# Two-layer conditioned trunk with forgetting attention, state-space mixing and gated feed-forward

A Trainium2 kernel in Tile, and a series of changes to it. Each change is traced through the code, then its result is given.

The kernel runs two layers over 512 tokens of width 1024, keeping the residual `xT` in SBUF. Most large products split each operand into a rounded `hi` part and a remainder `lo` in F32R, and add three matmuls per 128-row step into one PSUM bank. A `Weave` object counts estimated PE time in `W.t` and steps side generators such as `attention`, `ssm_quarter` and `finish` between the matmuls of the main jobs, and PE keeps that traced order. ACT, DVE and GpSimd split operands and do the elementwise work, and ACT and DVE evacuate PSUM. Tile generates the waits and hands out slots per tag: eleven `quad`, four `tmp`, three `wraw`, three `wpair`, four `g` banks and two each of `m` and `s`.

## The inputs

The reference program's inputs, by name, type and shape:

~~~text
x: float32 [1, 512, 1024]
c: float32 [1, 1024]
w_ada: float32 [2, 1024, 6144]
b_ada: float32 [2, 6144]
g_pre_mix: float32 [2, 1024]
g_post_mix: float32 [2, 1024]
g_pre_ffn: float32 [2, 1024]
g_post_ffn: float32 [2, 1024]
w_in: float32 [2, 1024, 4104]
lam_re: float32 [2, 32, 64]
lam_im: float32 [2, 32, 64]
log_dt: float32 [2, 32]
b_re: float32 [2, 32, 64, 16]
b_im: float32 [2, 32, 64, 16]
c_re: float32 [2, 32, 16, 64]
c_im: float32 [2, 32, 16, 64]
d_skip: float32 [2, 512]
w_glu: float32 [2, 512, 512]
b_glu: float32 [2, 512]
b_f: float32 [2, 8]
w_pa: float32 [2, 512, 1024]
w_pb: float32 [2, 512, 1024]
w_o: float32 [2, 1024, 1024]
w_ffn_gate: float32 [2, 1024, 2816]
w_ffn_up: float32 [2, 1024, 2816]
w_ffn_down: float32 [2, 2816, 1024]
~~~

## The kernel

This version passes the check below. Parts that the changes do not touch are left out, as marked.

~~~python
import contextlib
import numpy as np
import concourse.bacc as bacc
import concourse.bass as bass
import concourse.tile as tile
from concourse import mybir
from concourse.bass_utils import run_bass_kernel_spmd
from concourse.masks import make_causal_mask, make_identity
F32 = mybir.dt.float32
F32R = mybir.dt.float32r
BF16 = mybir.dt.bfloat16
I32 = mybir.dt.int32
AF = mybir.ActivationFunctionType
ALU = mybir.AluOpType
PSUM = bass.MemoryType.PSUM
L, S, D, FF = 2, 512, 1024, 2816
KT = D // 128
FT = FF // 128
H = 8
NP = 16
ROUND = 12582912.0
VB_ADA, VG1, VG2, VG3, VG4, VBG, VBF, VD = 0, 48, 56, 64, 72, 80, 84, 85
NV = 89
class Weave:
    def __init__(self, tc):
        self.tc = tc
        self.t = 0.0
        self.side = []
    def add(self, gen, delay=0.0, lift=0):
        self.side.append([self.t + delay, gen, lift])
    def step(self, e):
        try:
            with self.tc.high_priority(offset=e[2]) if e[2] else contextlib.nullcontext():
                e[0] = self.t + next(e[1])
        except StopIteration:
            self.side.remove(e)
    def poll(self):
        for e in list(self.side):
            if e[0] <= self.t:
                self.step(e)
    def wait(self, cond):
        while not cond():
            e = min(self.side, key=lambda e: e[0])
            self.t = max(self.t, e[0])
            self.step(e)
# ... lines 46 to 58 left out
def trunk(tc, a, out, dbg=None):
    nc = tc.nc
    v, g, sc, te = nc.vector, nc.gpsimd, nc.scalar, nc.tensor
    W = Weave(tc)
    def mm(o, lhsT, rhs, **kw):
        te.matmul(o, lhsT, rhs, **kw)
        n = rhs.free_size()
        if kw.get("tile_position", (0, 0))[1]:
            W.t += 0.025
        else:
            W.t += n / 2400 * (1 if rhs.dtype != F32 else 2 if kw.get("is_transpose") else 4)
    with contextlib.ExitStack() as ctx:
        ctx.enter_context(tc.manual_schedule(engines={mybir.EngineType.PE}))
        cp = ctx.enter_context(tc.tile_pool(name="cp", bufs=1))
        wp = ctx.enter_context(tc.tile_pool(name="wp", bufs=2))
        bp = ctx.enter_context(tc.tile_pool(name="bp", bufs=1))
        qp = ctx.enter_context(tc.tile_pool(name="qp", bufs=11))
        tp = ctx.enter_context(tc.tile_pool(name="tp", bufs=4))
        sp = ctx.enter_context(tc.tile_pool(name="sp", bufs=4))
        pg = ctx.enter_context(tc.tile_pool(name="pg", bufs=4, space=PSUM))
        ps = ctx.enter_context(tc.tile_pool(name="ps", bufs=2, space=PSUM))
        def slot(i, dt=F32, name="b", shape=(128, 4, 512)):
            return bp.tile(list(shape), dt, tag=f"slot{i}", name=name)
        def quad(shape=(128, 2, 512), dt=F32, name="p"):
            return qp.tile(list(shape), dt, tag="quad", name=name)
        def tmp(shape=(128, 512), dt=F32, name="t"):
            return tp.tile(list(shape), dt, tag="tmp", name=name)
        def ch(name="c"):
            return tp.tile([128, 2, 256], F32, tag="ch", name=name, bufs=4)
        def half(name="f"):
            return tp.tile([128, 256], F32, tag="half", name=name, bufs=3)
        def gps(name="gp"):
            return pg.tile([128, 512], F32, tag="g", name=name)
        def mps(name="mp"):
            return ps.tile([128, 512], F32, tag="m", name=name)
        def aps(name="ap"):
            return ps.tile([128, 512], F32, tag="s", name=name)
        xT = cp.tile([128, KT, S], F32, name="xT")
        vec = cp.tile([128, L, NV], F32, name="vec")
        lam = cp.tile([128, 3, L * NP], F32, name="lam")
        cc = cp.tile([128, KT], F32, name="cc")
# ... lines 100 to 103 left out
        nc.sync.dma_start(vec, a["vec"])
        ident = cp.tile([128, 128], F32, name="ident")
        make_identity(nc, ident)
        identb = cp.tile([128, 128], BF16, name="identb")
        make_identity(nc, identb)
        maskb = cp.tile([128, 128], BF16, name="maskb")
        make_causal_mask(nc, maskb, 1e30)
        ones = cp.tile([128, 32], F32, name="ones")
        g.memset(ones, 1.0)
        eye4 = cp.tile([128, 128], F32, name="eye4")
        g.memset(eye4, 0.0)
        for j in range(4):
            g.tensor_copy(eye4[32 * j:32 * j + 32, 0:32], ident[32 * j:32 * j + 32, 32 * j:32 * j + 32])
        cond = cp.tile([128, KT], F32, name="cond")
        sc.activation(cond, cc, AF.Silu)
        mod = cp.tile([128, L, 48], F32, name="mod")
        modg = cp.tile([128, L, 4, 8], F32, name="modg")
        hbg = cp.tile([128, L, 4], F32, name="hbg")
        v.tensor_scalar(hbg, vec[:, :, VBG:VBG + 4], 0.5, None, ALU.mult)
        have = set()
        def derive(l, m, c0, c1):
            sl = mod[:, l, 8 * m + c0:8 * m + c1]
            def gv(at):
                return vec[:, l, at + c0:at + c1]
            if m == 1:
# ... lines 129 to 135 left out
            if c1 == KT:
                have.add((l, m))
        def ada_first(q):
            p = mps("adap")
            for kh in range(2):
                w = slot(4 + (2 * q + kh) % 6, name="aw0", shape=(128, 4, 4, 128))
                nc.sync.dma_start(w, a["w_ada0"][q, kh])
                wv = w.rearrange("p k m (j i) -> p k j m i", j=4)
                for k in range(4):
                    kt = 4 * kh + k
                    for j in range(4):
                        mm(p[32 * j:32 * j + 32, 0:128], cond[:, kt:kt + 1].to_broadcast([128, 32]),
                           wv[:, k, j], start=(kt == 0), stop=(kt == KT - 1), tile_position=(0, 32 * j))
            tr = tmp([128, 2, 2, 32], name="adat")
            v.transpose(tr.rearrange("p a b c -> p (a b c)"), p[:, 0:128])
            for m in range(2):
                c0, c1 = 2 * q, 2 * q + 2
                v.tensor_tensor(mod[:, 0, 8 * m + c0:8 * m + c1], tr[:, m, :, 0],
                                vec[:, 0, 8 * m + c0:8 * m + c1], ALU.add)
                derive(0, m, c0, c1)
        def ada_later(ns, pace):
            for n in ns:
                l, m = divmod(n, 6)
                for hf in range(2):
                    acc = sp.tile([128, 512], F32, tag="acc", name="acc", bufs=1)
                    for q in range(4):
                        w = wp.tile([128, 1024], F32, tag="wraw", name="aw", bufs=3)
# ... lines 163 to 183 left out
        def unit(src, n=1024, at=None, lo_eng=None, pin=False):
            raw = wp.tile([128, 1024], F32, tag="wraw", name="wraw", bufs=3)
            nc.sync.dma_start(raw[:, 0:n], src)
            if at is None:
                w = wp.tile([128, 2, 1024], F32R, tag="wpair", name="wpair", bufs=3)
                at = w[:, 0], w[:, 1]
            hi, lo = (x[:, 0:n] for x in at)
            i = sc.copy(hi, raw[:, 0:n])
            j = (lo_eng or v).tensor_tensor(lo, raw[:, 0:n], hi.bitcast(F32), ALU.subtract)
            if pin:
                tc.keep_in_program_order(i)
                tc.keep_in_program_order(j)
            return hi, lo
        def at_quads():
            return quad([128, 1024], F32R, "khi"), quad([128, 1024], F32R, "klo")
        def at_slot(i):
            t = slot(i, F32R, "kept", (128, 2, 1024))
            return t[:, 0], t[:, 1]
        ALL = slice(0, 512)
        HALF = (slice(0, 256), slice(256, 512))
        def gemm(p, w, xs, kts, off=0, first=True, last=True, cs=ALL):
            hi, lo = w
            n = len(kts)
            for i, kt in enumerate(kts):
                c = off + 128 * i
                xh, xl = (x[:, cs] for x in xs(kt))
                mm(p[:, cs], hi[:, c:c + 128], xh, start=(first and i == 0), stop=False)
                mm(p[:, cs], hi[:, c:c + 128], xl, start=False, stop=False)
                mm(p[:, cs], lo[:, c:c + 128], xh, start=False, stop=(last and i == n - 1))
                if cs is ALL or i % 2:
                    W.poll()
        def split_x(hi, lo, src):
            sc.copy(hi, src)
            v.tensor_tensor(lo, src, hi.bitcast(F32), ALU.subtract)
        def kpair(ts):
            return lambda kt: (ts[0][kt // 4][:, kt % 4], ts[1][kt // 4][:, kt % 4])
        def rms_sums(sqs, n):
            nt = n // 128
            p = mps("ssp")
            for t in range(nt):
                for i, sq in enumerate(sqs):
                    mm(p[:, t:t + 1], sq[:, 128 * t:128 * t + 128], ones[:, 0:1],
                       start=(i == 0), stop=(i == len(sqs) - 1))
                    W.t += 0.2
            m, y, t1, t2 = (sp.tile([128, nt], F32, tag=x, name=x, bufs=2) for x in ("nm", "ny", "nt", "nu"))
            yi = sp.tile([128, nt], I32, tag="nyi", name="nyi", bufs=2)
            v.tensor_scalar(m, p[:, 0:nt], 1.0 / D, 1e-6, ALU.mult, ALU.add)
            v.tensor_scalar(yi, m.bitcast(I32), 1, None, ALU.arith_shift_right)
            v.tensor_scalar(yi, yi, -1, 0x5f3759df, ALU.mult, ALU.add)
            g0 = yi.bitcast(F32)
            v.tensor_tensor(t1, g0, g0, ALU.mult)
            v.tensor_tensor(t1, t1, m, ALU.mult)
            v.scalar_tensor_tensor(t2, t1, -10.0 / 3, t1, ALU.add, ALU.mult)
            v.scalar_tensor_tensor(y, t2, 5.0, g0, ALU.add, ALU.mult)
            v.scalar_tensor_tensor(t1, y, 0.375 * 0.375, y, ALU.mult, ALU.mult)
            v.tensor_tensor(t1, t1, m, ALU.mult)
            v.scalar_tensor_tensor(y, t1, -3.0, y, ALU.add, ALU.mult)
            f = -0.5 * 0.375
            return y, f
        def rms_bcast(yf, n):
            y, f = yf
            q = mps("rbp")
            for t in range(n // 128):
                mm(q[:, 128 * t:128 * t + 128], y[:, t:t + 1].to_broadcast([128, 128]), ident,
                   start=True, stop=True)
            rb = half("rb") if n == 256 else tmp(name="rb")
            sc.mul(rb, q[:, 0:n], f)
            return rb
        def add_sq(acc, src, k, e=None):
            n = src.shape[-1]
            if k == 0:
                sc.activation(acc, src, AF.Square)
            else:
                t = half("sqt") if n == 256 else tmp(name="sqt")
                sc.activation(t, src, AF.Square)
                (e or g).tensor_tensor(acc, acc, t, ALU.add)
        def new_h(r):
            t = [slot(i, F32R, "h") for i in r]
            return [t[0], t[2]], [t[1], t[3]]
        def h_pair(l, which, hs, rb, j, cs):
            gi, si = (0, 0) if which == 0 else (2, 24)
            n = cs.stop - cs.start
            if n > 256:
                w = [tmp([128, n], name="hw") for _ in range(2)]
                for i in range(2):
                    v.tensor_tensor(w[i], xT[:, 2 * j + i, cs], rb, ALU.mult)
            else:
                t = ch("hw")
                w = [t[:, 0], t[:, 1]]
                v.tensor_tensor(t, xT[:, 2 * j:2 * j + 2, cs], rb.unsqueeze(1).to_broadcast([128, 2, n]), ALU.mult)
            hi, lo = (x[j // 2][:, 2 * (j % 2):2 * (j % 2) + 2, cs] for x in hs)
            for i in range(2):
                k = 2 * j + i
                v.tensor_scalar(w[i], w[i], modg[:, l, gi, k:k + 1], mod[:, l, si + k:si + k + 1],
                                ALU.mult, ALU.add)
            if n > 256:
                for i in range(2):
                    sc.copy(hi[:, i], w[i])
                    ins = v.tensor_tensor(lo[:, i], w[i], hi[:, i].bitcast(F32), ALU.subtract)
                return ins.ins
            else:
                sc.copy(hi, t)
                v.tensor_tensor(lo, t, hi.bitcast(F32), ALU.subtract)
        class Next:
            def __init__(self, r):
                self.r, self.hs, self.made = r, None, [0, 0]
            def ready(self, hf, j=4):
                W.wait(lambda: self.made[hf] >= j)
        def finish(l, which, ys, acc, hf, nxt):
            cs = HALF[hf]
            last = (l, which) == (L - 1, 1)
            with tc.high_priority(offset=300):
                yf = rms_sums([acc[:, cs]], 256)
            yield 3.0
            rb = rms_bcast(yf, 256)
            rb2 = rb.unsqueeze(1).to_broadcast([128, 2, 256])
            if not last:
                sq = ch("sq")
            for j in range(4):
                t = ys[j // 2][:, 2 * (j % 2):2 * (j % 2) + 2, cs]
                xs = xT[:, 2 * j:2 * j + 2, cs]
                (g if j % 2 else v).tensor_tensor(t, t, rb2, ALU.mult)
                v.tensor_tensor(xs, xs, t, ALU.add)
                if last:
                    (nc.sync, nc.scalar)[j % 2].dma_start(out[:, 2 * j:2 * j + 2, cs], xs)
# ... lines 309 to 316 left out
            v.tensor_tensor(sq[:, 0], sq[:, 0], sq[:, 1], ALU.add)
            yield WAIT["f"]
            with tc.high_priority(offset=300):
                yf = rms_sums([sq[:, 0]], 256)
            yield 3.0
            rb = rms_bcast(yf, 256)
            if nxt.hs is None:
                nxt.hs = new_h(nxt.r)
            nl, nw = (l, 1) if which == 0 else (l + 1, 0)
            need = {(nl, 3 * nw), (nl, 3 * nw + 1)}
            while not need <= have:
                yield 1.0
            for j in range(4):
                h_pair(nl, nw, nxt.hs, rb, j, cs)
                nxt.made[hf] = j + 1
                yield 1.9
        def y_tile(l, which, ys, acc, p, m, k, cs):
            gi = 1 if which == 0 else 3
            if which:
                o = ys[m // 4][:, m % 4, cs]
                v.tensor_tensor(o, p[:, cs], o, ALU.add)
                add_sq(acc[:, cs], o, k, v if cs is not ALL else None)
                sc.activation(o, o, AF.Copy, scale=modg[:, l, gi, m:m + 1])
                return
            sc.activation(ys[m // 4][:, m % 4, cs], p[:, cs], AF.Copy, scale=modg[:, l, gi, m:m + 1])
            add_sq(acc[:, cs], p[:, cs], k, v if k > 5 else None)
        def small(name):
            return cp.tile([128, L * NP], F32, name=name)
        bank = []
        def sm():
            t, n = bank
            bank[1] = n + 1
            return t[n % 64 // 32][:, n % 32]
        def TT(x, y, op):
            o = sm()
            v.tensor_tensor(o, x, y, op)
            return o
        def TS(x, s1, op0, s2=None, op1=None):
            o = sm()
            if op1 is None:
                v.tensor_scalar(o, x, s1, None, op0)
            else:
                v.tensor_scalar(o, x, s1, s2, op0, op1)
            return o
        def STT(x, s, y, op0, op1):
            o = sm()
            v.scalar_tensor_tensor(o, x, s, y, op0, op1)
            return o
        def rnd(x, scale):
            k = TS(x, scale, ALU.mult)
            k = TS(k, ROUND, ALU.add)
            return TS(k, ROUND, ALU.subtract)
        def expf(x):
            x = TS(x, -87.0, ALU.max, 88.0, ALU.min)
            k = rnd(x, 1.4426950408889634)
            r = STT(k, -0.693359375, x, ALU.mult, ALU.add)
            r = STT(k, 2.12194440e-4, r, ALU.mult, ALU.add)
            cf = [1.0, 1.0 / 2, 1.0 / 6, 1.0 / 24, 1.0 / 120, 1.0 / 720, 1.0 / 5040]
            p = TS(r, cf[6], ALU.mult)
            for c in cf[5::-1]:
                p = STT(p, c, r, ALU.add, ALU.mult)
            p = TS(p, 1.0, ALU.add)
            k = TS(k, 127.0, ALU.add, 8388608.0, ALU.mult)
            ki = sm().bitcast(I32)
            v.tensor_copy(ki, k)
            return TT(p, ki.bitcast(F32), ALU.mult)
        def cmul(xr, xi, yr, yi):
            re = TT(TT(xr, yr, ALU.mult), TT(xi, yi, ALU.mult), ALU.subtract)
            im = TT(TT(xr, yi, ALU.mult), TT(xi, yr, ALU.mult), ALU.add)
            return re, im
        def unitize(xr, xi):
            n = TT(TT(xr, xr, ALU.mult), TT(xi, xi, ALU.mult), ALU.add)
            f = TS(n, -0.5, ALU.mult, 1.5, ALU.add)
            return TT(xr, f, ALU.mult), TT(xi, f, ALU.mult)
        rho4 = small("rho4")
        f0 = [small("f0r"), small("f0i")]
        lpw = [cp.tile([128, L * NP, 3], F32, name=f"lpw{i}") for i in range(2)]
        lpn = [cp.tile([128, L * NP, 3], F32, name=f"lpn{i}") for i in range(2)]
        lpd = [cp.tile([128, L * NP, 4], F32, name=f"lpd{i}") for i in range(2)]
        head = cp.tile([128, 2, L * NP, 8], F32, name="head")
        phs = [[small(f"ph{k}{i}") for i in range(2)] for k in range(4)]
        def ssm_small():
# ... lines 399 to 414 left out
            m = STT(j, -4.0, k, ALU.mult, ALU.add)
            ma = STT(m, -1.0, m, ALU.mult, ALU.max)
            cq = held[:, 3]
            sq = held[:, 4]
            v.tensor_scalar(cq, ma, -1.0, 1.0, ALU.mult, ALU.add)
            t = TS(ma, -1.0, ALU.mult, 2.0, ALU.add)
            v.tensor_tensor(sq, t, m, ALU.mult)
            e = held[:, 5]
            v.tensor_copy(e, expf(ar))
            p = TS(z, 1.0 / 362880, ALU.mult)
            for c in (-1.0 / 5040, 1.0 / 120, -1.0 / 6):
                p = STT(p, c, z, ALU.add, ALU.mult)
            s0 = STT(p, 1.0, rr, ALU.add, ALU.mult)
# ... lines 428 to 432 left out
            c1 = [held[:, 6], held[:, 7]]
            v.tensor_copy(c1[0], cr)
            v.tensor_copy(c1[1], ci)
            lp = [[lpd[i][:, :, 3 - k] for i in range(2)] for k in range(4)]
            for i in range(2):
                v.tensor_tensor(lp[0][i], e, c1[i], ALU.mult)
            for k, (x, y) in ((1, (0, 0)), (2, (1, 0)), (3, (1, 1))):
# ... lines 440 to 443 left out
                for i in range(2):
                    v.tensor_copy(lpw[i][:, :, k], lp[k][i])
                    v.tensor_scalar(lpn[i][:, :, k], lp[k][i], -1.0, None, ALU.mult)
            n = TT(TT(lre, lre, ALU.mult), TT(lam[:, 1], lam[:, 1], ALU.mult), ALU.add)
            inv = sm()
            v.reciprocal(inv, n)
            gr = TT(lre, inv, ALU.mult)
# ... lines 451 to 477 left out
        def ssm_quarter(l, q, st):
            ps4 = slice(NP * l + 4 * q, NP * l + 4 * q + 4)
            C = quad([128, 1024], name="C")
# ... lines 481 to 485 left out
            def halves(tile, k0, k1):
                for h in range(2):
                    yield slice(64 * h, 64 * h + 64), tile[64 * h:64 * h + 64, :, k0:k1, h, :]
# ... lines 489 to 502 left out
            B = quad([128, 2, 4, 4, 2, 16], name="B")
# ... lines 504 to 514 left out
            G = quad([128, 2, 4, 4, 2, 16], name="G")
# ... lines 516 to 521 left out
            T = quad([128, 2, 4, 128], name="T")
# ... lines 523 to 534 left out
            M = quad([128, 2, 4, 128], name="M")
# ... lines 536 to 549 left out
            U = st["U"]
            S_ = []
# ... lines 552 to 602 left out
        def u_chunks(st, un, u_slot):
            U = slot(u_slot, name="U", shape=(128, NP, 128))
            for q in range(4):
                p = mps("utp")
                for j in range(4):
                    mm(p[:, 128 * j:128 * j + 128], un[:, 4 * q + j].rearrange("p a b -> p (a b)"),
                       ident, is_transpose=True, start=True, stop=True)
                sc.copy(U[:, 4 * q:4 * q + 4].rearrange("p a b -> p (a b)"), p)
                if q < 3:
                    yield 0.4
            yield 0.8
            st["U"] = U
        jobs = []
        def job(cost, n, prep, body):
            jobs.append((cost, (n, n) if isinstance(n, int) else n, prep, body))
        def tok_part(p, w, hx, q, lhs_cols):
            for kk in range(2):
                kt = 2 * q + kk
                wh, wl = (x[:, 512 * kk:512 * kk + 512] for x in w)
                for t in range(4):
                    xh, xl = (lhs_cols(x, t) for x in hx(kt))
                    mm(p[t], xh, wh, start=(kt == 0), stop=False)
                    mm(p[t], xh, wl, start=False, stop=False)
                    mm(p[t], xl, wh, start=False, stop=(kt == KT - 1))
                    if t % 2:
                        W.poll()
        def tok_jobs(src, st, lhs_cols, evac):
            box = []
            def body(q, w):
                if q == 0:
                    box.extend(gps("tokp") for _ in range(4))
                tok_part(box, w, st["hx"], q, lhs_cols)
                if q == 3:
                    evac(box)
            for q in range(4):
                job(5.2, 1, lambda q=q: unit(src[q]), lambda w, q=q: body(q, w))
        def chunk_cols(x, j):
            return x.rearrange("p (c j) -> p j c", j=4)[:, j]
        def u_done(st, R, p):
            un = slot(R[7], name="un", shape=(128, NP, 4, 32))
            for j in range(4):
                sc.copy(un[:, :, j], p[j].rearrange("p (a b) -> p a b", b=32))
            W.add(u_chunks(st, un, R[8]), 1.0)
        def qk_evac(st, m, p, cs):
            if m < 4:
                sc.activation(st["q"][:, m, cs], p[:, cs], AF.Copy, scale=-0.125)
            else:
                sc.copy(st["k"][:, m - 4, cs], p[:, cs])
        def qk_src(l, m):
            return a["w_q"][l, m] if m < 4 else a["w_k"][l, m - 4]
        def start_ssm(l, R, st):
            st["z"] = slot(R[9], name="z")
            st["nz"] = 0
            W.add(ssm_quarter(l, 0, st))
        def forget(l, st, fw):
            p = gps("fp")
            for kt in range(KT):
                xh, xl = st["hx"](kt)
                mm(p, fw[:, kt], xh, start=(kt == 0), stop=False)
                mm(p, fw[:, kt], xl, start=False, stop=(kt == KT - 1))
            fa, fb, fc = (tmp([8, 512], name=n) for n in ("fa", "fb", "fc"))
            sc.activation(fb, p[32:40, :], AF.Identity, bias=vec[32:40, l, VBF:VBF + 1])
            v.tensor_tensor(fa, p[0:8, :], fb, ALU.add)
            v.scalar_tensor_tensor(fb, fa, -1.0, fa, ALU.mult, ALU.max)
            sc.activation(fb, fb, AF.Exp, scale=-1.0)
            sc.activation(fb, fb, AF.Ln, bias=1.0)
            v.tensor_scalar(fa, fa, 0.0, None, ALU.min)
            v.tensor_tensor(fa, fa, fb, ALU.subtract)
            v.tensor_tensor_scan(fc, ones[0:8, 0:1].to_broadcast([8, 512]), fa, 0.0, ALU.mult, ALU.add)
            st["cum"] = tc.dram_tile([8, 512], F32, name=f"cumd{l}")
            nc.sync.dma_start(st["cum"], fc)
        def f_weights(l):
            fraw = sp.tile([128, KT, 8], F32, tag="fraw", name="fraw", bufs=1)
            nc.sync.dma_start(fraw, a["w_f"][l])
            fw = wp.tile([128, KT, 128], F32R, tag="wraw", name="fw", bufs=3)
            g.memset(fw.bitcast(F32), 0.0)
            sc.copy(fw[:, :, 0:8], fraw)
            v.tensor_tensor(fw[:, :, 32:40], fraw, fw[:, :, 0:8].bitcast(F32), ALU.subtract)
            return fw
        def attention(st):
            qs, ks, vs = st["q"], st["k"], st["v"]
            ah = st["ah"] = []
            cbs = {}
            def decay(hp):
                cb = cbs[hp] = [tmp(name="cb") for _ in range(2)]
                for e in range(2):
                    nc.sync.dma_start(cb[e], st["cum"][2 * hp + e:2 * hp + e + 1, :].to_broadcast([128, 512]))
            qk_of = {}
            def split_heads(hp):
                qq, kk = quad(dt=F32R, name="qq"), quad(dt=F32R, name="kk")
                hl = quad(dt=F32R, name="kh")
                kh, kl = hl[:, 0], hl[:, 1]
                sc.copy(kh, ks[:, hp])
                v.tensor_tensor(kl, ks[:, hp], kh.bitcast(F32), ALU.subtract)
                for e in range(2):
                    own, other = (slice(64 * x, 64 * x + 64) for x in (e, 1 - e))
                    sc.copy(qq[own, e], qs[own, hp])
                    v.tensor_tensor(qq[other, e], qs[own, hp], qq[own, e].bitcast(F32), ALU.subtract)
                    sc.copy(kk[own, e], kh[own].bitcast(F32))
                    g.tensor_copy(kk[other, e], kh[own])
                qk_of[hp] = qq, kk, kl
            def scores(hp, i):
                n = 128 * (i + 1)
                cb = cbs[hp]
                qq, kk, kl = qk_of[hp]
                sx = quad(name="sx")
                ss = [aps("sps") for _ in range(2)]
                w, cs = max(n, 256), slice(128 * i, 128 * i + 128)
                for e in range(2):
                    own = slice(64 * e, 64 * e + 64)
                    mm(ss[e][:, 0:w], qq[:, e, cs], kk[:, e, 0:w], start=True, stop=False)
                    mm(ss[e][:, 0:w], qq[own, e, cs], kl[own, 0:w], start=False, stop=False)
                for e in range(2):
                    s = ss[e]
                    mm(s[:, n - 128:n], identb, maskb, start=False, stop=True)
                    mn, rs, rr = (sp.tile([128, 1], F32, tag=t, name=t) for t in ("mn", "rs", "rr"))
                    v.tensor_tensor_reduce(sx[:, e, 0:n], s[:, 0:n], cb[e][:, 0:n], 1.0, 3.0e38,
                                           ALU.add, ALU.min, mn)
                    sc.activation(sx[:, e, 0:n], sx[:, e, 0:n], AF.Exp, scale=-1.0, bias=mn, accum_out=rs)
                    v.reciprocal(rr, rs)
                    g.tensor_scalar(sx[:, e, 0:n], sx[:, e, 0:n], rr, 0.0, ALU.mult, ALU.add)
                return sx
            def turn(i, sx):
                n = 128 * (i + 1)
                pt = quad(name="pt")
                for e in range(2):
                    tps = mps("tps")
                    for j in range(i + 1):
                        mm(tps[:, 128 * j:128 * j + 128], sx[:, e, 128 * j:128 * j + 128], ident,
                           is_transpose=True, start=True, stop=True)
                    sc.copy(pt[:, e, 0:n], tps[:, 0:n])
                return pt
            def output(hp, i, pt):
                if i == 0:
                    ah.append(quad(dt=F32R, name="ah"))
                o = gps("ops")
                for j in range(i + 1):
                    for e in range(2):
                        h = 2 * hp + e
                        mm(o[64 * e:64 * e + 64, 0:128], vs[:, j, 64 * h:64 * h + 64],
                           pt[:, e, 128 * j:128 * j + 128], start=(j == 0), stop=(j == i),
                           tile_position=(0, 64 * e))
                cs = slice(128 * i, 128 * i + 128)
                split_x(ah[hp][:, 0, cs], ah[hp][:, 1, cs], o[:, 0:128])
            todo = [(hp, i) for hp in range(H // 2) for i in range(4)]
            todo.reverse()
            ts, os_ = [], []
            free = W.t
            coming = None
            decay(0)
            split_heads(0)
            yield 4.0
            while todo or ts or os_:
                now = W.t
                deep = 2 if "pa" in st else 1
                if coming and (deep > 1 or todo[-1][0] == coming == 1):
                    decay(coming)
                    split_heads(coming)
                    free, coming = max(free, now + WAIT["h"]), None
                if os_ and os_[0][0] <= now and "glu" in st:
                    _, b, pt = os_.pop(0)
                    output(*b, pt)
                elif ts and ts[0][0] <= now and len(os_) < deep:
                    _, b, sx = ts.pop(0)
                    pt = turn(b[1], sx)
                    os_.append((W.t + WAIT["o"], b, pt))
                elif todo and todo[-1][0] in qk_of and free <= now and len(ts) < 2:
                    b = todo.pop()
                    sx = scores(*b)
                    ts.append((W.t + WAIT["t"] + 0.4 * b[1], b, sx))
                    free = W.t + WAIT["s"]
                    if b[1] >= 2 and b[0] < 3 and b[0] + 1 not in qk_of:
                        coming = b[0] + 1
                else:
                    due = [x[0] for x in os_[:1]] + [x[0] for x in ts[:1] if len(os_) < deep]
                    if todo and len(ts) < 2:
                        due.append(free)
                    yield max(min(due) - now, 0.2) if due else 0.2
            st["att"] = True
        def mix_jobs(l, R, st, done, nxt):
            for m in range(done, 8):
                def body(w, m=m):
                    p = gps("qkp")
                    gemm(p, w, st["hx"], range(KT))
                    qk_evac(st, m, p, ALL)
                job(5.2, 1, lambda m=m: unit(qk_src(l, m)), body)
            def v_evac(p):
                st["v"] = slot(R[6], name="v")
                for t in range(4):
                    sc.copy(st["v"][:, t], p[t])
            tok_jobs(a["w_v"][l], st, lambda x, t: x[:, 128 * t:128 * t + 128], v_evac)
            job(3.5, 0, lambda: f_weights(l), lambda fw: forget(l, st, fw))
            ma = []
            def ga_body(w, m):
                if m == 0:
                    t = slot(R[7], name="ma")
                    ma.extend(t[:, i] for i in range(4))
                if m >= 4:
                    ma.append(tp.tile([128, 512], F32, tag="ch", name="ma", bufs=4))
                p = gps("gap")
                gemm(p, w, st["hx"], range(KT))
                sc.activation(ma[m], p, AF.Tanh, scale=0.5)
            for m in range(KT):
                job(5.2, 1, lambda m=m: unit(a["w_ga"][l, m]), lambda w, m=m: ga_body(w, m))
            yh, yl = [], []
            def glu(ws):
                z = st["z"]
                zh, zl = ([x[:, i] for x in [quad(dt=F32R, name=n) for _ in range(2)] for i in range(2)]
                          for n in ("zh", "zl"))
                p = [gps("glup") for _ in range(4)]
                for kt in range(4):
                    W.wait(lambda: st["nz"] > kt)
                    split_x(zh[kt], zl[kt], z[:, kt])
                W.add(attention(st))
                for kt in range(4):
                    for m in range(4):
                        gemm(p[m], [x[:, 512 * (m % 2) + 128 * kt:] for x in ws[m // 2]],
                             lambda _: (zh[kt], zl[kt]), [kt], first=(kt == 0), last=(kt == 3))
                    W.poll()
                for x, n in ((yh, "yh"), (yl, "yl")):
                    x.extend(t[:, i] for t in [quad(dt=F32R, name=n) for _ in range(2)] for i in range(2))
                for m in range(4):
                    t = tmp(name="glu")
                    sc.activation(t, p[m], AF.Tanh, bias=hbg[:, l, m:m + 1], scale=0.5)
                    v.scalar_tensor_tensor(t, t, 1.0, z[:, m], ALU.add, ALU.mult)
                    sc.mul(yh[m], t, 0.5)
                    v.scalar_tensor_tensor(yl[m], t, 0.5, yh[m].bitcast(F32), ALU.mult, ALU.subtract)
                st["glu"] = True
            job(10.4, 2, lambda: [unit(a["w_glu"][l, i]) for i in range(2)], glu)
            def pa_body(w, m0):
                for i in range(2):
                    p = gps("pap")
                    gemm(p, w, lambda kt: (yh[kt], yl[kt]), range(4), off=512 * i)
                    o = ma[m0 + i]
                    v.scalar_tensor_tensor(o, o, 1.0, p, ALU.add, ALU.mult)
                if m0 == 6:
                    st["pa"] = True
            sgs = []
            def gb_body(w, m):
                if m % 4 == 0:
                    t = slot(R[8 + m // 4], name="sg")
                    sgs.extend(t[:, i] for i in range(4))
                p = gps("gbp")
                gemm(p, w, st["hx"], range(KT))
                sc.activation(sgs[m], p, AF.Tanh, scale=0.5)
            for m in range(KT):
                job(5.2, 1, lambda m=m: unit(a["w_gb"][l, m]), lambda w, m=m: gb_body(w, m))
                if m == 0:
                    for i in range(4):
                        job(5.2, 1, lambda i=i: unit(a["w_pa"][l, i]), lambda w, i=i: pa_body(w, 2 * i))
            ms = []
            def pb_body(w, m0):
                W.wait(lambda: "att" in st)
                if m0 == 0:
# ... lines 857 to 871 left out
            def wo_end(p, hf, m, k, end):
                y_tile(l, 0, o_st["y"], o_st["acc"], p, m, k, HALF[hf])
                if end:
                    W.add(finish(l, 0, o_st["y"], o_st["acc"], hf, nxt), WAIT["y"])
# ... lines 876 to 893 left out
            def wo_unit(m):
                return unit(a["w_o"][l, m], at=at_slot(R[{0: 6, 2: 8, 5: 7, 6: 9}[m]]) if m in (0, 2, 5, 6) else at_quads(),
                            lo_eng=g if m in (1, 3) else v)
# ... lines 897 to 899 left out
            for k, m in enumerate((1, 0, 5, 3, 2, 6, 4, 7)):
                job(2.6, 0, None, lambda _, k=k, m=m: wo_body(None, 1, m, k, k == 7))
        def ffn_jobs(l, R, prev, nxt):
            act = {}
            def hx(kt):
                return kpair(prev.hs)(kt)
            def new_act(f):
# ... lines 907 to 910 left out
                if n % 2 == 0:
                    t = slot(R[n // 2], F32R, "act", (128, 2, 2, 512))
                    act[f], act[f + 1] = t[:, 0], t[:, 1]
            def silu(pa, cs):
                t = tmp([128, cs.stop - cs.start], name="sil")
                sc.activation(t, pa[:, cs], AF.Silu)
                return t
            def joined(f, t, pb, cs):
                t2 = tmp([128, cs.stop - cs.start], name="actf")
                v.tensor_tensor(t2, t, pb[:, cs], ALU.mult)
                split_x(act[f][:, 0, cs], act[f][:, 1, cs], t2)
# ... lines 922 to 946 left out
            def kept_one(f, ws, hf):
                if hf == 0:
                    kept[f] = ws
                    if f == 4:
                        new_act(f)
                one(f, kept[f], HALF[hf])
            def gu(f, at):
                return [unit(a[w][l, f], at=at[i]() if at[i] else None, lo_eng=(g, v)[i])
                        for i, w in enumerate(("w_gate", "w_up"))]
            def in_r(i):
                return lambda: at_slot(R[i])
# ... lines 958 to 972 left out
            def up(w, f):
                new_act(f)
                p = gps("upp")
                gemm(p, w, hx, range(KT))
                joined(f, box.pop(f), p, ALL)
            d_st = {}
            def ax(kt):
                return act[kt][:, 0], act[kt][:, 1]
            def d_unit(m, k0, k1, at=None):
                return unit(a["w_down"][l, m, :, 128 * k0:128 * k1], 128 * (k1 - k0), at=at)
            def down_first(w, m):
# ... lines 984 to 1022 left out
        def first_jobs(l, R, prev, st):
# ... lines 1024 to 1038 left out
            def body(w, hf, m):
                if (hf, m) == (0, 4):
                    st["k"] = slot(R[5], name="k")
                if hf == 0:
                    kept[m] = w
                p = gps("qkp")
                gemm(p, kept[m], st["hx"], range(KT), cs=HALF[hf])
                qk_evac(st, m, p, HALF[hf])
            def w_unit(m):
                return unit(qk_src(l, m), at=at_slot(R[m]) if m > 5 else None if m == 2 else at_quads(), lo_eng=g)
            for hf in range(2):
                job(10.4, ((1, 0), (0, 1))[hf], None if hf else lambda: [w_unit(m) for m in range(4)],
                    lambda ws, hf=hf: first4(ws, hf))
                for m in range(4, 8):
                    job(2.6, 0, None if hf else lambda m=m: w_unit(m), lambda w, hf=hf, m=m: body(w, hf, m))
            job(0.0, 0, None, lambda _: start_ssm(l, R, st))
            tok_jobs(a["w_u"][l], st, chunk_cols, lambda p: u_done(st, R, p))
        WARM = [34]
        SSMQ = 0
        WAIT = {"h": 6.0, "y": 2.0, "f": 7.5, "b": 9.0, "g": 2.0, "x": 12.0, "z": 1.8, "s": 4.2, "t": 3.2, "o": 2.2}
        R = list(range(10))
        st = {}
        p = gps("warm")
        for _ in range(WARM[0]):
            mm(p[:, 0:128], ident, ident, start=True, stop=True)
        acc = [tmp(name="sq") for _ in range(2)]
        for k in range(KT):
            e = k % 2
            t = acc[e] if k < 2 else tmp(name="sqt")
            if e and k < 7:
                v.tensor_tensor(t, xT[:, k], xT[:, k], ALU.mult)
            else:
                sc.activation(t, xT[:, k], AF.Square)
            if k >= 2:
                v.tensor_tensor(acc[e], acc[e], t, ALU.add)
        v.tensor_tensor(acc[0], acc[0], acc[1], ALU.add)
        yf = rms_sums(acc[0:1], 512)
        ada_first(0)
        rb = rms_bcast(yf, 512)
        hs = new_h(R[0:4])
        st["hx"] = kpair(hs)
        pu = [gps("tokp") for _ in range(4)]
        for q in range(4):
            ins = h_pair(0, 0, hs, rb, q, ALL)
            if q == SSMQ:
                with tc.issue_after(ins):
                    ssm_small()
            w = unit(a["w_u"][0, q], lo_eng=g)
            if q < 3:
                ada_first(q + 1)
            tok_part(pu, w, st["hx"], q, chunk_cols)
        u_done(st, R, pu)
        start_ssm(0, R, st)
        st["q"], st["k"] = slot(R[4], name="q"), slot(R[5], name="k")
        done = 0
        for l in range(L):
            if l:
                st = {"hx": lambda kt, n=nxt: kpair(n.hs)(kt)}
                first_jobs(l, R, nxt, st)
                done = 8
            nxt = Next(R[6:10])
            mix_jobs(l, R, st, done, nxt)
            prev, nxt = nxt, Next(R[6:10])
            ffn_jobs(l, R, prev, nxt)
            R = R[6:10] + R[0:6]
        W.run(jobs)
        W.wait(lambda: not W.side)
def pack(inp):
    f = {k: np.asarray(x) for k, x in inp.items()}
    o = {}
    def tiles(w):
        l, k, m = w.shape
        w = w.reshape(l, k // 128, 128, m // 128, 128).transpose(0, 3, 2, 1, 4)
        return np.ascontiguousarray(w.reshape(l, m // 128, 128, k))
    def pairs(w):
        t = tiles(w)
        l, m, p, k = t.shape
        t = t.reshape(l, m // 2, 2, p, k).transpose(0, 1, 3, 2, 4)
        return np.ascontiguousarray(t.reshape(l, m // 2, p, 2 * k))
    def wide(w):
        w = w.reshape(L, 4, 2, 128, 512).transpose(0, 1, 3, 2, 4)
        return np.ascontiguousarray(w.reshape(L, 4, 128, 1024))
# ... lines 1121 to 1142 left out
    vec = np.zeros((128, L, NV), np.float32)
    def cols(at, w):
        n = w.shape[1] // 128
        vec[:, :, at:at + n] = w.reshape(L, n, 128).transpose(2, 0, 1)
# ... lines 1147 to 1155 left out
    def gs(w):
        w = w.reshape((L, NP, 2, 64) + w.shape[3:])
        w = np.moveaxis(w, (2, 3), (0, 1))
        return w.reshape((128,) + w.shape[2:])
# ... lines 1160 to 1166 left out
def kernel(**inputs):
# ... lines 1168 to 1170 left out
    for name, arr in packed.items():
        arrays[f"in_{name}_dram"] = arr
        args[name] = nc.dram_tensor(f"in_{name}_dram", arr.shape, mybir.dt.from_np(arr.dtype),
                                    kind="ExternalInput").ap()
    out = nc.dram_tensor("out_0_dram", (128, KT, S), F32, kind="ExternalOutput").ap()
# ... lines 1176 to 1181 left out
~~~

## The check

Each version is built for the chip and then run in the instruction-level simulator with its race detector on. The run must end, and the outputs must be finite and agree with the reference within bounds. A version can fail by a data race (a PSUM bank conflict among them), a semaphore race, a deadlock, NaN or inf, wrong values, a read of memory that it has not written, or a refusal by the build. The simulator fills memory that was never written with NaN and refuses most reads of bytes that still belong to an earlier tile. Tile gives a tile its slot at its first write; tiles of one tag take their slots in the order in which the code first writes them, while other ready work may be reordered; a deadlock over slots is found when the kernel is built.

## Change 1, to the kernel above

~~~diff
--- before.py
+++ after.py
@@ -63,7 +63,7 @@
     def mm(o, lhsT, rhs, **kw):
         te.matmul(o, lhsT, rhs, **kw)
         n = rhs.free_size()
-        if kw.get("tile_position", (0, 0))[1]:
+        if any(kw.get("tile_position", (0, 0))):
             W.t += 0.025
         else:
             W.t += n / 2400 * (1 if rhs.dtype != F32 else 2 if kw.get("is_transpose") else 4)
@@ -278,9 +278,9 @@
                                 ALU.mult, ALU.add)
             if n > 256:
                 for i in range(2):
-                    sc.copy(hi[:, i], w[i])
+                    ic = sc.copy(hi[:, i], w[i])
                     ins = v.tensor_tensor(lo[:, i], w[i], hi[:, i].bitcast(F32), ALU.subtract)
-                return ins.ins
+                return ins.ins, ic.ins
             else:
                 sc.copy(hi, t)
                 v.tensor_tensor(lo, t, hi.bitcast(F32), ALU.subtract)
@@ -421,6 +421,7 @@
             v.tensor_tensor(sq, t, m, ALU.mult)
             e = held[:, 5]
             v.tensor_copy(e, expf(ar))
+            yield
             p = TS(z, 1.0 / 362880, ALU.mult)
             for c in (-1.0 / 5040, 1.0 / 120, -1.0 / 6):
                 p = STT(p, c, z, ALU.add, ALU.mult)
@@ -433,6 +434,7 @@
             c1 = [held[:, 6], held[:, 7]]
             v.tensor_copy(c1[0], cr)
             v.tensor_copy(c1[1], ci)
+            yield
             lp = [[lpd[i][:, :, 3 - k] for i in range(2)] for k in range(4)]
             for i in range(2):
                 v.tensor_tensor(lp[0][i], e, c1[i], ALU.mult)
@@ -444,6 +446,7 @@
                 for i in range(2):
                     v.tensor_copy(lpw[i][:, :, k], lp[k][i])
                     v.tensor_scalar(lpn[i][:, :, k], lp[k][i], -1.0, None, ALU.mult)
+            yield
             n = TT(TT(lre, lre, ALU.mult), TT(lam[:, 1], lam[:, 1], ALU.mult), ALU.add)
             inv = sm()
             v.reciprocal(inv, n)
@@ -615,8 +618,8 @@
         jobs = []
         def job(cost, n, prep, body):
             jobs.append((cost, (n, n) if isinstance(n, int) else n, prep, body))
-        def tok_part(p, w, hx, q, lhs_cols):
-            for kk in range(2):
+        def tok_part(p, w, hx, q, lhs_cols, ks=(0, 1)):
+            for kk in ks:
                 kt = 2 * q + kk
                 wh, wl = (x[:, 512 * kk:512 * kk + 512] for x in w)
                 for t in range(4):
@@ -653,7 +656,7 @@
         def start_ssm(l, R, st):
             st["z"] = slot(R[9], name="z")
             st["nz"] = 0
-            W.add(ssm_quarter(l, 0, st))
+            W.add(ssm_quarter(l, 0, st), SSMD if l == 0 else 0.0)
         def forget(l, st, fw):
             p = gps("fp")
             for kt in range(KT):
@@ -709,9 +712,11 @@
                 ss = [aps("sps") for _ in range(2)]
                 w, cs = max(n, 256), slice(128 * i, 128 * i + 128)
                 for e in range(2):
+                    mm(ss[e][:, 0:w], qq[:, e, cs], kk[:, e, 0:w], start=True, stop=False)
+                for e in range(2):
                     own = slice(64 * e, 64 * e + 64)
-                    mm(ss[e][:, 0:w], qq[:, e, cs], kk[:, e, 0:w], start=True, stop=False)
-                    mm(ss[e][:, 0:w], qq[own, e, cs], kl[own, 0:w], start=False, stop=False)
+                    mm(ss[e][:, 0:w], qq[own, e, cs], kl[own, 0:w], start=False, stop=False,
+                       tile_position=(64 * e, 0))
                 for e in range(2):
                     s = ss[e]
                     mm(s[:, n - 128:n], identb, maskb, start=False, stop=True)
@@ -780,12 +785,16 @@
                     yield max(min(due) - now, 0.2) if due else 0.2
             st["att"] = True
         def mix_jobs(l, R, st, done, nxt):
+            def f_job(at):
+                if at == FP[l]:
+                    job(3.5, 0, lambda: f_weights(l), lambda fw: forget(l, st, fw))
             for m in range(done, 8):
                 def body(w, m=m):
                     p = gps("qkp")
                     gemm(p, w, st["hx"], range(KT))
                     qk_evac(st, m, p, ALL)
                 job(5.2, 1, lambda m=m: unit(qk_src(l, m)), body)
+                f_job(m)
             def v_evac(p):
                 st["v"] = slot(R[6], name="v")
                 for t in range(4):
@@ -804,6 +813,7 @@
                 sc.activation(ma[m], p, AF.Tanh, scale=0.5)
             for m in range(KT):
                 job(5.2, 1, lambda m=m: unit(a["w_ga"][l, m]), lambda w, m=m: ga_body(w, m))
+                f_job(30 + m)
             yh, yl = [], []
             def glu(ws):
                 z = st["z"]
@@ -1053,14 +1063,23 @@
                     job(2.6, 0, None if hf else lambda m=m: w_unit(m), lambda w, hf=hf, m=m: body(w, hf, m))
             job(0.0, 0, None, lambda _: start_ssm(l, R, st))
             tok_jobs(a["w_u"][l], st, chunk_cols, lambda p: u_done(st, R, p))
-        WARM = [34]
-        SSMQ = 0
+        WARM = [40, 20, 0, 0, 0]
+        SSMQ = [1, 1, 0, 2]
+        smalls = ssm_small()
+        ACQ = 0
+        FP = [3, 20]
+        ORD = [0, 0, 0]
+        SSMD = 25.0
+        w_next = None
         WAIT = {"h": 6.0, "y": 2.0, "f": 7.5, "b": 9.0, "g": 2.0, "x": 12.0, "z": 1.8, "s": 4.2, "t": 3.2, "o": 2.2}
         R = list(range(10))
         st = {}
-        p = gps("warm")
-        for _ in range(WARM[0]):
-            mm(p[:, 0:128], ident, ident, start=True, stop=True)
+        def warm(n):
+            if n:
+                p = mps("warm")
+                for _ in range(n):
+                    mm(p[:, 0:128], ident, ident, start=True, stop=True)
+        warm(WARM[0])
         acc = [tmp(name="sq") for _ in range(2)]
         for k in range(KT):
             e = k % 2
@@ -1079,14 +1098,24 @@
         st["hx"] = kpair(hs)
         pu = [gps("tokp") for _ in range(4)]
         for q in range(4):
-            ins = h_pair(0, 0, hs, rb, q, ALL)
-            if q == SSMQ:
+            ins, ic = h_pair(0, 0, hs, rb, q, ALL)
+            for _ in range(SSMQ[q]):
                 with tc.issue_after(ins):
-                    ssm_small()
-            w = unit(a["w_u"][0, q], lo_eng=g)
-            if q < 3:
+                    next(smalls, None)
+            if q < ACQ:
+                w = w_next or unit(a["w_u"][0, q], lo_eng=g)
+                with tc.issue_after(ic):
+                    w_next = unit(a["w_u"][0, q + 1], lo_eng=g)
+            else:
+                w = w_next or unit(a["w_u"][0, q], lo_eng=g)
+                w_next = None
+            warm(WARM[q + 1])
+            if q < 3 and ORD[q] == 0:
                 ada_first(q + 1)
-            tok_part(pu, w, st["hx"], q, chunk_cols)
+            tok_part(pu, w, st["hx"], q, chunk_cols, (0,))
+            if q < 3 and ORD[q] == 1:
+                ada_first(q + 1)
+            tok_part(pu, w, st["hx"], q, chunk_cols, (1,))
         u_done(st, R, pu)
         start_ssm(0, R, st)
         st["q"], st["k"] = slot(R[4], name="q"), slot(R[5], name="k")
~~~

The change makes `ssm_small` a generator traced in four pieces, delays layer 0's `ssm_quarter`, splits `tok_part`, puts the row-tiled `kl` matmuls in `scores` behind both full-array ones with an explicit `tile_position`, and adds `f_job` placements of `forget`. Two things are to be checked: whether each layer's `forget` calls leave one valid `st["cum"]` before `decay` reads it, and whether the row-tiled matmuls accumulate correctly onto the full-array ones in each `ss[e]`.

`FP = [3, 20]`, and `f_job(at)` queues a job only when `at == FP[l]`. Layer 0 has `done` 0, so `f_job(3)` queues one `forget`, and the unchanged job behind the `w_v` jobs queues another. Layer 1 has `done` 8; its `f_job` calls pass only 30 to 37, so it keeps the unchanged job alone. Both layer-0 calls compute the same rows from `st["hx"]` and `a["w_f"][l]` and bind `st["cum"]`. `attention` is added inside `glu`, queued behind them, so `decay` reads a written tile.

Each `aps` tile is [128, 512] F32, 2 KiB, so `ss[0]` and `ss[1]` are separate banks. The full-array matmul opens bank `ss[e]` with `start=True` on columns `0:w`. The tiled one takes partitions 64e to 64e + 63 of `qq` and `kl`, matching `tile_position=(64 * e, 0)`, and writes the same columns with `start=False`. The Trainium skill's PSUM page states that this adds where the bit is set, and that different row tiles must not access one bank at the same time. Neither rule is broken, and the mask matmul closes complete sums.

Verdict: it passes the check.

Result: the version passed the check.

## Change 2, on top of change 1

~~~diff
--- before.py
+++ after.py
@@ -800,7 +800,7 @@
                 for t in range(4):
                     sc.copy(st["v"][:, t], p[t])
             tok_jobs(a["w_v"][l], st, lambda x, t: x[:, 128 * t:128 * t + 128], v_evac)
-            job(3.5, 0, lambda: f_weights(l), lambda fw: forget(l, st, fw))
+            f_job(20)
             ma = []
             def ga_body(w, m):
                 if m == 0:
~~~

The change replaces the unconditional `forget` job after the `w_v` jobs with `f_job(20)`, which queues it there only when `FP[l]` is 20. Two things are to be checked: whether `forget` is queued exactly once for each layer and sets `st["cum"]` before `decay` reads it, and whether layer 0's remaining placement lets `fw` and `fa`, `fb`, `fc` get their `wraw` and `tmp` slots.

`FP = [3, 20]` is compared with every index that `mix_jobs` passes. For layer 0 these are 0 to 7, 20 and 30 to 37, and only 3 matches. For layer 1 `done` is 8, so they are 20 and 30 to 37, and only 20 matches. Each layer queues one `forget`, after the fourth q/k job or after the `w_v` jobs. `glu` is queued behind both positions and alone adds `attention`, so `decay` finds `st["cum"]` bound, and Tile makes its DMA wait for the DMA from `fc`.

`fw` is [128, 8, 128] F32R, 4 KiB per partition, the size of the other `wraw` tiles. Its last readers are the sixteen matmuls of `forget`, which besides `fw` need only `st["hx"]` and a `g` bank. `fa`, `fb` and `fc` take three of the four `tmp` slots, and every reader stands inside `forget`, the last ones being the subtraction, the scan and the DMA to `st["cum"]`. No release depends on a PE instruction after `forget`, so these tiles get their slots and give them back.

Verdict: it passes the check.

Result: the version passed the check.

## Change 3, on top of change 2

~~~diff
--- before.py
+++ after.py
@@ -5,7 +5,7 @@
 import concourse.tile as tile
 from concourse import mybir
 from concourse.bass_utils import run_bass_kernel_spmd
-from concourse.masks import make_causal_mask, make_identity
+from concourse.masks import make_identity
 F32 = mybir.dt.float32
 F32R = mybir.dt.float32r
 BF16 = mybir.dt.bfloat16
@@ -104,10 +104,6 @@
         nc.sync.dma_start(vec, a["vec"])
         ident = cp.tile([128, 128], F32, name="ident")
         make_identity(nc, ident)
-        identb = cp.tile([128, 128], BF16, name="identb")
-        make_identity(nc, identb)
-        maskb = cp.tile([128, 128], BF16, name="maskb")
-        make_causal_mask(nc, maskb, 1e30)
         ones = cp.tile([128, 32], F32, name="ones")
         g.memset(ones, 1.0)
         eye4 = cp.tile([128, 128], F32, name="eye4")
@@ -217,6 +213,8 @@
             v.tensor_tensor(lo, src, hi.bitcast(F32), ALU.subtract)
         def kpair(ts):
             return lambda kt: (ts[0][kt // 4][:, kt % 4], ts[1][kt // 4][:, kt % 4])
+        H_PRIO = [0, 0, 0, 0]
+        X_ENG = "vgvg"
         def rms_sums(sqs, n):
             nt = n // 128
             p = mps("ssp")
@@ -245,10 +243,10 @@
             q = mps("rbp")
             for t in range(n // 128):
                 mm(q[:, 128 * t:128 * t + 128], y[:, t:t + 1].to_broadcast([128, 128]), ident,
-                   start=True, stop=True)
+                   is_transpose=True, start=True, stop=True)
             rb = half("rb") if n == 256 else tmp(name="rb")
             sc.mul(rb, q[:, 0:n], f)
-            return rb
+            return rb, q
         def add_sq(acc, src, k, e=None):
             n = src.shape[-1]
             if k == 0:
@@ -294,15 +292,18 @@
             last = (l, which) == (L - 1, 1)
             with tc.high_priority(offset=300):
                 yf = rms_sums([acc[:, cs]], 256)
-            yield 3.0
-            rb = rms_bcast(yf, 256)
-            rb2 = rb.unsqueeze(1).to_broadcast([128, 2, 256])
+            yield 3.01
+            rb, rbp = rms_bcast(yf, 256)
+            rb2, rbp2 = (x.unsqueeze(1).to_broadcast([128, 2, 256]) for x in (rb, rbp[:, 0:256]))
             if not last:
                 sq = ch("sq")
             for j in range(4):
                 t = ys[j // 2][:, 2 * (j % 2):2 * (j % 2) + 2, cs]
                 xs = xT[:, 2 * j:2 * j + 2, cs]
-                (g if j % 2 else v).tensor_tensor(t, t, rb2, ALU.mult)
+                if X_ENG[j] == "g":
+                    g.tensor_tensor(t, t, rb2, ALU.mult)
+                else:
+                    v.scalar_tensor_tensor(t, t, yf[1], rbp2, ALU.mult, ALU.mult)
                 v.tensor_tensor(xs, xs, t, ALU.add)
                 if last:
                     (nc.sync, nc.scalar)[j % 2].dma_start(out[:, 2 * j:2 * j + 2, cs], xs)
@@ -319,7 +320,7 @@
             with tc.high_priority(offset=300):
                 yf = rms_sums([sq[:, 0]], 256)
             yield 3.0
-            rb = rms_bcast(yf, 256)
+            rb, _ = rms_bcast(yf, 256)
             if nxt.hs is None:
                 nxt.hs = new_h(nxt.r)
             nl, nw = (l, 1) if which == 0 else (l + 1, 0)
@@ -327,7 +328,8 @@
             while not need <= have:
                 yield 1.0
             for j in range(4):
-                h_pair(nl, nw, nxt.hs, rb, j, cs)
+                with tc.high_priority(offset=H_PRIO[j]) if H_PRIO[j] else contextlib.nullcontext():
+                    h_pair(nl, nw, nxt.hs, rb, j, cs)
                 nxt.made[hf] = j + 1
                 yield 1.9
         def y_tile(l, which, ys, acc, p, m, k, cs):
@@ -707,6 +709,9 @@
             def scores(hp, i):
                 n = 128 * (i + 1)
                 cb = cbs[hp]
+                for e in range(2):
+                    g.affine_select(out=cb[e][:, n - 128:n], in_=cb[e][:, n - 128:n], compare_op=ALU.is_ge, fill=1e30,
+                                    base=0, pattern=[[-1, 128]], channel_multiplier=1)
                 qq, kk, kl = qk_of[hp]
                 sx = quad(name="sx")
                 ss = [aps("sps") for _ in range(2)]
@@ -715,11 +720,10 @@
                     mm(ss[e][:, 0:w], qq[:, e, cs], kk[:, e, 0:w], start=True, stop=False)
                 for e in range(2):
                     own = slice(64 * e, 64 * e + 64)
-                    mm(ss[e][:, 0:w], qq[own, e, cs], kl[own, 0:w], start=False, stop=False,
+                    mm(ss[e][:, 0:w], qq[own, e, cs], kl[own, 0:w], start=False, stop=True,
                        tile_position=(64 * e, 0))
                 for e in range(2):
                     s = ss[e]
-                    mm(s[:, n - 128:n], identb, maskb, start=False, stop=True)
                     mn, rs, rr = (sp.tile([128, 1], F32, tag=t, name=t) for t in ("mn", "rs", "rr"))
                     v.tensor_tensor_reduce(sx[:, e, 0:n], s[:, 0:n], cb[e][:, 0:n], 1.0, 3.0e38,
                                            ALU.add, ALU.min, mn)
@@ -738,7 +742,7 @@
                     sc.copy(pt[:, e, 0:n], tps[:, 0:n])
                 return pt
             def output(hp, i, pt):
-                if i == 0:
+                if i == 3:
                     ah.append(quad(dt=F32R, name="ah"))
                 o = gps("ops")
                 for j in range(i + 1):
@@ -749,7 +753,7 @@
                            tile_position=(0, 64 * e))
                 cs = slice(128 * i, 128 * i + 128)
                 split_x(ah[hp][:, 0, cs], ah[hp][:, 1, cs], o[:, 0:128])
-            todo = [(hp, i) for hp in range(H // 2) for i in range(4)]
+            todo = [(hp, i) for hp in range(H // 2) for i in (3, 2, 1, 0)]
             todo.reverse()
             ts, os_ = [], []
             free = W.t
@@ -776,7 +780,7 @@
                     sx = scores(*b)
                     ts.append((W.t + WAIT["t"] + 0.4 * b[1], b, sx))
                     free = W.t + WAIT["s"]
-                    if b[1] >= 2 and b[0] < 3 and b[0] + 1 not in qk_of:
+                    if b[1] <= NXT and b[0] < 3 and b[0] + 1 not in qk_of:
                         coming = b[0] + 1
                 else:
                     due = [x[0] for x in os_[:1]] + [x[0] for x in ts[:1] if len(os_) < deep]
@@ -1069,6 +1073,11 @@
         ACQ = 0
         FP = [3, 20]
         ORD = [0, 0, 0]
+        eng = {"g": g, "v": v}
+        LO_F = ["gv", "gv", "gv", "gv", "gv"]
+        LO_O = "vgvgvvvv"
+        LO_Q = "gggggggg"
+        NXT = 0
         SSMD = 25.0
         w_next = None
         WAIT = {"h": 6.0, "y": 2.0, "f": 7.5, "b": 9.0, "g": 2.0, "x": 12.0, "z": 1.8, "s": 4.2, "t": 3.2, "o": 2.2}
@@ -1093,7 +1102,7 @@
         v.tensor_tensor(acc[0], acc[0], acc[1], ALU.add)
         yf = rms_sums(acc[0:1], 512)
         ada_first(0)
-        rb = rms_bcast(yf, 512)
+        rb, _ = rms_bcast(yf, 512)
         hs = new_h(R[0:4])
         st["hx"] = kpair(hs)
         pu = [gps("tokp") for _ in range(4)]
~~~

The change moves causal masking from a matmul to `affine_select` on `cb`, reverses the block order in `attention`, makes `rms_bcast` a transpose, and lets `finish` read its PSUM tile. Two things are to be checked: whether in-place masking leaves every `cb` column that later `scores` blocks read correct, and whether `rbp` holds the broadcast `y` and keeps its slot until the last vector read.

`todo` now gives each pair blocks 3, 2, 1, 0, with `n` 512, 384, 256, 128. `affine_select` rewrites only `cb[e][:, n - 128:n]`, keeping entries where row minus column is at least 0 and filling 1e30 elsewhere. The next block reads `cb[e][:, 0:n]` with `n` smaller by 128, so it never reads a masked column of an earlier block. Each pair's `decay` loads fresh tiles. `s` holds negated scores, so 1e30 becomes an `Exp` result of zero. `ah` is made at `i == 3`, the pair's first output.

`y[:, t:t + 1].to_broadcast([128, 128])` holds `y` of row k in every column. The Trainium skill's TensorE page gives a transpose as `in.T @ identity`, so every output row holds the 128 values of `y`. `rb` is that times `f`; the DVE form multiplies by `yf[1]`, the same `f`, with one PSUM input, and GpSimd keeps the SBUF copy. Tile holds the `m` slot through all accessors. The DVE reads need only `ys`, written earlier, and `rbp`, so no later PE instruction delays its release.

Verdict: it passes the check.

Result: the version passed the check.
